# A change to a kernel

A Trainium2 kernel in Tile for eight cores. Each change is traced through the code before it is run; then its result is given, and at the end why.

## The inputs

From the reference program:

~~~python
D_MODEL = 1024
BATCH = 1
SEQ = 2048
DEPTH = 1
HEAD_DIM = 64
RWKV_HEADS = 8
RWKV_WIDTH = RWKV_HEADS * HEAD_DIM
DECAY_LORA = 32
AAA_LORA = 32
ATTN_HEADS = 8
ATTN_WIDTH = ATTN_HEADS * HEAD_DIM
MIX_WIDTH = RWKV_WIDTH + ATTN_WIDTH
Q_RANK = 256
KV_RANK = 128
IDX_HEADS = 4
IDX_DIM = 64
TOPK_MAX = 256
Q_BLOCK = 128
NORM_EPS = 1e-6
LN_EPS = 1e-5
GN_EPS = 64e-5
SHIFT_SIZES = [RWKV_WIDTH, RWKV_WIDTH, RWKV_WIDTH, DECAY_LORA, AAA_LORA]
SHIFT_COLS = sum(SHIFT_SIZES)
IN_SIZES = [SHIFT_COLS, RWKV_WIDTH, Q_RANK, KV_RANK, IDX_DIM, IDX_HEADS, ATTN_WIDTH]
IN_COLS = sum(IN_SIZES)
SHIFT_SPLITS = np.cumsum(SHIFT_SIZES)[:-1].tolist()
IN_SPLITS = np.cumsum(IN_SIZES)[:-1].tolist()
kernel_name = "hymba_rwkv7_dsa_hybrid"
_drawn_inputs = setup_float32
def setup_float32(seed: int = 0) -> dict:
    key = jax.random.key(0)
    ks = jax.random.split(key, 24)
    L = DEPTH
    f32 = jnp.float32
    nrm = lambda k, shape, scale: scale * jax.random.normal(k, shape, f32)
    gain = lambda k, shape: 1.0 + 0.05 * jax.random.normal(k, shape, f32)
    hd = (L, RWKV_HEADS, HEAD_DIM)
    return {
        "x": nrm(ks[0], (BATCH, SEQ, D_MODEL), 1.0),
        "norm_g": gain(ks[1], (L, D_MODEL)),
        "w_in": nrm(ks[2], (L, D_MODEL, IN_COLS), D_MODEL ** -0.5),
        "mu_shift": jax.random.uniform(ks[3], (L, SHIFT_COLS), f32),
        "w0": jax.random.uniform(ks[4], (L, RWKV_WIDTH), f32, -2.0, 2.0),
        "w_up": nrm(ks[5], (L, DECAY_LORA, RWKV_WIDTH), 0.5 * DECAY_LORA ** -0.5),
        "a0": nrm(ks[6], (L, RWKV_WIDTH), 0.5),
        "a_up": nrm(ks[7], (L, AAA_LORA, RWKV_WIDTH), 0.5 * AAA_LORA ** -0.5),
        "k_k": 0.85 + 0.05 * jax.random.normal(ks[8], hd, f32),
        "k_a": gain(ks[9], hd),
        "r_k": nrm(ks[10], hd, 0.1),
        "gn_g": gain(ks[11], hd),
        "gn_b": nrm(ks[12], hd, 0.02),
        "q_norm_g": gain(ks[13], (L, Q_RANK)),
        "kv_norm_g": gain(ks[14], (L, KV_RANK)),
        "w_uq": nrm(ks[15], (L, Q_RANK, ATTN_WIDTH), Q_RANK ** -0.5),
        "w_uk": nrm(ks[16], (L, ATTN_HEADS, KV_RANK, HEAD_DIM), KV_RANK ** -0.5),
        "w_uv": nrm(ks[17], (L, ATTN_HEADS, KV_RANK, HEAD_DIM), KV_RANK ** -0.5),
        "w_qidx": nrm(ks[18], (L, Q_RANK, IDX_HEADS * IDX_DIM), Q_RANK ** -0.5),
        "kidx_g": gain(ks[19], (L, IDX_DIM)),
        "kidx_b": nrm(ks[20], (L, IDX_DIM), 0.02),
        "w_out": nrm(ks[21], (L, MIX_WIDTH, D_MODEL), MIX_WIDTH ** -0.5),
        "final_g": gain(ks[22], (D_MODEL,)),
    }
def setup_float32(seed=0):
    import zlib
    import numpy as np
    out = dict(_drawn_inputs(seed))
    spreads = {}
    factors = {'k_k': 200.0,
     'gn_g': 9.408,
     'gn_b': 24.479,
     'q_norm_g': 6.994,
     'kv_norm_g': 8.0,
     'kidx_g': 7.665,
     'kidx_b': 8.0,
     'w_up': 2.828,
     'k_a': 2.845,
     'r_k': 2.78}
    for name, (base, spread) in spreads.items():
        noise = np.random.default_rng([zlib.crc32(name.encode()), seed]).standard_normal(out[name].shape)
        drawn = base * np.exp(spread * noise) if base else spread * noise
        out[name] = __import__('jax').numpy.asarray(drawn.astype(out[name].dtype))
    for name, factor in factors.items():
        out[name] = (out[name] * factor).astype(out[name].dtype)
    return out
def setup_inputs():
    return {k: jnp.asarray(v).astype(jnp.bfloat16) for k, v in setup_float32(0).items()}
~~~

## The kernel

This version passes the check below. Parts that the changes do not touch are left out, as marked.

~~~python
import math
import concourse.bass as bass
from concourse import mybir
F32 = mybir.dt.float32
I32 = mybir.dt.int32
BF = mybir.dt.bfloat16
H = mybir.dt.float16
AF = mybir.ActivationFunctionType
OP = mybir.AluOpType
AX = mybir.AxisListType
ALL = ("core_a", "core_b", "hbm")
G8 = [list(range(8))]
NIT = 13
DBG = None
def input_shard_spec():
    return {
        "w_up": (None, None, ALL),
        "a_up": (None, None, ALL),
        "w0": (None, ALL),
        "a0": (None, ALL),
        "k_k": (None, ALL, None),
        "k_a": (None, ALL, None),
        "r_k": (None, ALL, None),
        "gn_g": (None, ALL, None),
        "gn_b": (None, ALL, None),
    }
def kernel(tc, ins, outs):
    nc = tc.nc
    V, S, P, G, Q = nc.vector, nc.scalar, nc.tensor, nc.gpsimd, nc.sync
    out = outs[0]
    def dbg(name, ap):
        if DBG is not None:
            t = nc.dram_tensor("dbg_" + name, list(ap.shape), ap.dtype)
            nc.sync.dma_start(out=t[tuple(slice(None) for _ in ap.shape)], in_=ap)
            DBG.append(name)
    def act(o, i, f, **kw):
        return S.activation(out=o, in_=i, func=f, **kw)
    def stt(o, a, s, b, o0, o1, eng=None, **kw):
        return (eng or V).scalar_tensor_tensor(out=o, in0=a, scalar=s, in1=b, op0=o0, op1=o1, **kw)
    def ts(o, a, s1, o0, s2=None, o1=None, eng=None, **kw):
        e = eng or V
        if o1 is None:
            return e.tensor_scalar(out=o, in0=a, scalar1=s1, scalar2=None, op0=o0, **kw)
        return e.tensor_scalar(out=o, in0=a, scalar1=s1, scalar2=s2, op0=o0, op1=o1, **kw)
    def tt(o, a, b, op, eng=None):
        return (eng or V).tensor_tensor(out=o, in0=a, in1=b, op=op)
    def opn(name, **kw):
        cm = tc.sbuf_pool(name=name, bufs=kw.pop("bufs", 1), reuse_waits="tile")
        return cm, cm.__enter__()
    def bcast(dst, src, repeat, pat="R p f -> S p R f", a2a=False):
        with tc.collective(replica_groups=G8, shared_outs=[dst[:]], sems=1) as cc:
            (sem,) = cc.sems
            nd = len(dst.shape) - 2
            names = " ".join("abcd"[:nd])
            d = dst[:].rearrange("p r %s -> p r (%s)" % (names, names)) if nd > 1 else dst[:]
            kw = {"rearrange": pat} if a2a else {"repeat": pat}
            inc = cc.remote_dma_broadcast_einops(d, src, remote_sem=sem, **kw)
            cc.wait_inc(sem, inc, acquire=[dst[:]])
    def a2a_rows(dst, src):
        with tc.collective(replica_groups=G8, shared_outs=[dst[:]], sems=1) as cc:
            (sem,) = cc.sems
            inc = 0
            for g_ in range(2):
                inc += cc.remote_dma_broadcast_einops(dst[:, :, g_, :], src[g_ * 64:(g_ + 1) * 64, :, :, :], remote_sem=sem,
                                                      rearrange="R f S h t -> S (h f) R t")
            cc.wait_inc(sem, inc, acquire=[dst[:]])
    with (
        tc.sbuf_pool(name="c", bufs=1) as C,
# ... lines 69 to 73 left out
    ):
        def dm(dt=F32):
            return PS.tile([128, 512 if dt == F32 else 1024], dt, tag="dm", name="dm")
        def rm(dt=F32):
            return PR.tile([128, 512 if dt == F32 else 1024], dt, tag="rm", name="rm")
        cmS, SP = opn("S")
# ... lines 80 to 84 left out
        xo = C.tile([128, 2, 1024], BF, name="xo")
        Q.dma_start(out=xo[:, 0, :], in_=x[bass.ds(pid * 128, 128), :])
        Q.dma_start(out=xo[:, 1, :], in_=x[bass.ds((pid + 4) % 8 * 128 + 1024, 128), :])
        def wload(lo, hi, name, tag=None):
            t = A.tile([128, 8, 512 if tag else hi - lo], BF, tag=tag or name, name=name)
            Q.dma_start(out=t[:, :, 0:hi - lo], in_=wink[:, :, lo:hi])
            return t
# ... lines 92 to 95 left out
        wuq = A.tile([128, 2, 512], BF, name="wuq")
        Q.dma_start(out=wuq[:], in_=ins["w_uq"][0].rearrange("(k p) c -> p k c", p=128))
        wuk = A.tile([128, 8, 64], BF, name="wuk")
        Q.dma_start(out=wuk[:], in_=ins["w_uk"][0].rearrange("h r d -> r h d"))
        idf = C.tile([128, 128], F32, name="idf")
        V.memset(idf[:], 0.0)
        G.affine_select(out=idf[:], in_=idf[:], compare_op=OP.not_equal, fill=1.0, base=0,
                        pattern=[[-1, 128]], channel_multiplier=1)
        grow = A.tile([128, 1024], BF, name="grow")
        G.dma_start(out=grow[:], in_=ins["norm_g"][0].partition_broadcast(128))
        idh = C.tile([128, 128], H, name="idh")
        V.tensor_copy(out=idh[:], in_=idf[:])
        idb = C.tile([128, 128], BF, name="idb")
        V.tensor_copy(out=idb[:], in_=idf[:])
        gq = A.tile([128, 256], F32, name="gq")
        G.dma_start(out=gq[:], in_=ins["q_norm_g"][0].partition_broadcast(128))
        gkv = A.tile([128, 256], F32, name="gkv")
        G.dma_start(out=gkv[:, 0:128], in_=ins["kv_norm_g"][0].partition_broadcast(128))
        G.dma_start(out=gkv[:, 128:192], in_=ins["kidx_g"][0].partition_broadcast(128))
        G.dma_start(out=gkv[:, 192:256], in_=ins["kidx_b"][0].partition_broadcast(128))
        wqi = A.tile([128, 2, 256], F32, name="wqi")
        G.dma_start(out=wqi[:], in_=ins["w_qidx"][0].rearrange("(k p) c -> p k c", p=128))
        mhalf = C.tile([128, 4], F32, name="mhalf")
        V.memset(mhalf[:], -0.5)
        rows = C.tile([32, 128], BF, name="rows")
        V.memset(rows[:], 0.0)
        wup = C.tile([128, 64], BF, name="wup")
        aup = C.tile([128, 64], BF, name="aup")
# ... lines 124 to 129 left out
        Q.dma_start(out=rows[3:4, :].rearrange("a (h c) -> a h c", h=2), in_=mu[:, 1536:1600].unsqueeze(1).broadcast_to([1, 2, 64]))
# ... lines 131 to 137 left out
        wuv = C.tile([128, 8, 64], BF, name="wuv")
        Q.dma_start(out=wuv[:], in_=ins["w_uv"][0].rearrange("h r d -> r h d"))
        def rsq(dst, src, n, div, eps):
            t = W2.tile([128, 4], F32, tag="rs", name="rs")
            ts(t[:, 0:n], src, 1.0 / div, OP.mult, eps, OP.add)
            tt(dst, t[:, 0:n], mhalf[:, 0:n], OP.pow, eng=G)
        ssq = C.tile([128, 2], F32, name="ssq")
        ro = C.tile([128, 2], F32, name="ro")
        xhT = A.tile([128, 8, 256], H, name="xhT")
        xlT = A.tile([128, 8, 256], H, name="xlT")
        for i in range(2):
            act(W2.tile([128, 1024], BF, tag="bl", name="junk")[:], xo[:, i, :], AF.Square, accum_out=ssq[:, i:i + 1])
            rsq(ro[:, i:i + 1], ssq[:, i:i + 1], 1, 1024.0, 1e-6)
        for i in range(2):
            xn = A.tile([128, 1024], F32, tag="xn", name="xn", bufs=2)
            xh = A.tile([128, 1024], H, tag="xh", name="xh", bufs=2)
            xl = A.tile([128, 1024], H, tag="xl", name="xl", bufs=2)
# ... lines 155 to 162 left out
        po = A.tile([128, 2, 452], F32, name="po")
# ... lines 164 to 170 left out
        ag = C.tile([128, 7, 128], H, name="ag")
# ... lines 172 to 177 left out
        sq4 = C.tile([128, 4], F32, name="sq4")
        rq4 = C.tile([128, 4], F32, name="rq4")
        bst = C.tile([128, 2, 6], F32, name="bst")
        bag = C.tile([128, 2, 2], F32, name="bag")
        rk2 = C.tile([128, 2], F32, name="rk2")
        for i in range(2):
            act(W2.tile([128, 1024], BF, tag="bl", name="junk")[:, 0:256], po[:, i, 0:256], AF.Square, accum_out=sq4[:, i:i + 1])
            act(W2.tile([128, 1024], BF, tag="bl", name="junk")[:, 0:128], po[:, i, 256:384], AF.Square, accum_out=sq4[:, 2 + i:3 + i])
# ... lines 186 to 190 left out
        cq = A.tile([128, 2, 256], F32, name="cq")
        kn = A.tile([128, 2, 64], F32, name="kn")
        k2 = A.tile([128, 2, 128], H, name="k2")
# ... lines 194 to 204 left out
        V.tensor_copy(out=ag[:, 0:4, :], in_=pt[:, 0:512].rearrange("p (a t) -> p a t", a=4))
        ev = C.tile([128, 8, 7, 128], H, name="ev")
        bcast(ev, ag[:].rearrange("p a t -> p (a t)"), True)
        id2 = C.tile([128, 64], BF, name="id2")
        tt(id2[:], idf[:, 0:64], idf[:, 64:128], OP.add)
        m2 = C.tile([128, 128], BF, name="m2")
        ml = C.tile([128, 64], BF, name="ml")
# ... lines 212 to 221 left out
        blk = C.tile([128, 128], BF, name="blk")
# ... lines 223 to 225 left out
        i8 = C.tile([128, 8], F32, name="i8")
        G.iota(i8[:], pattern=[[1, 8]], base=0, channel_multiplier=0, allow_small_or_imprecise_dtypes=True)
        ip = C.tile([128, 1], F32, name="ip")
        G.iota(ip[:], pattern=[[0, 1]], base=0, channel_multiplier=1, allow_small_or_imprecise_dtypes=True)
        pv = V.partition_id()
        pf = C.tile([128, 1], F32, name="pf")
        V.tensor_copy(out=pf[:], in_=i8[:, bass.ds(pv, 1)])
        f1 = C.tile([128, 1], F32, name="f1")
        nf = C.tile([128, 1], F32, name="nf")
        ts(f1[:], pf[:], 3.5, OP.is_lt)
        ts(nf[:], pf[:], 3.5, OP.is_gt)
        tA = C.tile([128, 1], F32, name="tA")
        tB = C.tile([128, 1], F32, name="tB")
        tX = C.tile([128, 1], F32, name="tX")
# ... lines 240 to 243 left out
        tmpc = C.tile([128, 1], F32, name="tmpc")
# ... lines 245 to 248 left out
        tB2 = C.tile([128, 1], F32, name="tB2")
        ts(tB2[:], tB[:], -1024.0, OP.add)
        offX = C.tile([128, 1], F32, name="offX")
# ... lines 252 to 254 left out
        col = C.tile([128, 32], F32, name="col")
        V.tensor_copy(out=col[:], in_=ppb[:, 0:32])
        c1mu = C.tile([128, 4], F32, name="c1mu")
        ts(c1mu[:], col[:, 0:4], -1.0, OP.mult, 1.0, OP.add)
        hw0 = C.tile([128, 2], F32, name="hw0")
        ts(hw0[:], col[:, 4:6], 0.5, OP.mult)
        c1ka = C.tile([128, 1], F32, name="c1ka")
        ts(c1ka[:], col[:, 7:8], -1.0, OP.mult, 1.0, OP.add)
        nkk = C.tile([128, 1], F32, name="nkk")
        ts(nkk[:], col[:, 6:7], -1.0, OP.mult)
        wi = C.tile([128, 2, 4], F32, name="wi")
        sg = C.tile([128, 3, 4], F32, name="sg")
        aw = C.tile([128, 2, 4], F32, name="aw")
# ... lines 268 to 271 left out
        tmp4 = C.tile([128, 4], F32, name="tmp4")
# ... lines 273 to 276 left out
        cqT = A.tile([128, 2, 256], F32, name="cqT")
        cqTh = A.tile([128, 2, 256], H, name="cqTh")
# ... lines 279 to 284 left out
        q2 = A.tile([128, 2, 4, 2, 2, 64], H, name="q2")
        qiT = C.tile([128, 3, 4, 2, 128], H, tag="qiT", name="qiT")
        for i in range(2):
# ... lines 288 to 290 left out
            qs = W2.tile([128, 4, 64], F32, tag="qs", name="qs")
# ... lines 292 to 302 left out
        def blend(dst, a, b, n):
            t = W2.tile([128, 1024], H, tag="bl", name="bl")
            ts(t[:, 0:n], a, nf[:], OP.mult)
            stt(dst, b, f1[:], t[:, 0:n], OP.mult, OP.add)
# ... lines 307 to 309 left out
        wukT = A.tile([128, 4, 128], BF, name="wukT")
# ... lines 311 to 313 left out
        V.tensor_copy(out=wukT[:], in_=pt[:, 0:512].rearrange("p (c r) -> p c r", c=4))
        qT = A.tile([128, 4, 256], H, name="qT")
        for c in range(4):
            mm = dm()
            for kt in range(2):
                P.matmul(mm[:, 0:256], lhsT=wuq[:, kt, c * 128:(c + 1) * 128], rhs=cqTh[:, kt, :], start=(kt == 0), stop=(kt == 1))
            act(qT[:, c, :], mm[:, 0:256], AF.Copy)
        qaT = C.tile([128, 3, 8, 128], H, name="qaT")
        for h in range(8):
            o = (h % 2) * 64
            mm = dm()
            P.matmul(mm[:, 0:256], lhsT=wukT[o:o + 64, h // 2, :], rhs=qT[o:o + 64, h // 2, :], start=True, stop=True)
            act(qaT[:, 0:2, h, :], mm[:, 0:256].rearrange("p (i t) -> p i t", i=2), AF.Copy, scale=0.125)
        blend(qaT[:, 2, :, :].rearrange("p h t -> p (h t)"), qaT[:, 0, :, :].rearrange("p h t -> p (h t)"),
              qaT[:, 1, :, :].rearrange("p h t -> p (h t)"), 1024)
        wga = wload(2564, 3076, "wga", "wA")
        def pairs(ws, dp):
            t = A.tile([128, 8, 2, 2, 64], BF, tag="wx", name="wx", bufs=4)
            for g_, w in enumerate(ws):
                V.tensor_copy(out=t[:, :, :, g_, :], in_=w[:, :, dp * 128:(dp + 1) * 128].rearrange("p k (d f) -> p k d f", d=2))
            return t
        def projs(t):
            mm = rm()
            for d2 in range(2):
                for k in range(8):
                    P.matmul(mm[:, d2 * 256:(d2 + 1) * 256], lhsT=t[:, k, d2, :, :].rearrange("p g f -> p (g f)"),
                             rhs=xhT[:, k, :], start=(k == 0), stop=(k == 7))
            return mm
        with tc.issue_after(last_x.ins):
            wx1 = [pairs((wr, wk), dp) for dp in range(4)]
        wv = wload(1024, 1536, "wv", "wB")
        wg = wload(1600, 2112, "wg", "wC")
        snd1 = A.tile([128, 8, 2, 128], H, name="snd1")
        for dp in range(4):
# ... lines 348 to 351 left out
            else:
                act(o, mm[:], AF.Copy)
        rcv1 = C.tile([128, 8, 2, 128], H, name="rcv1")
        a2a_rows(rcv1, snd1)
        wx2 = [pairs((wv, wg), dp) for dp in range(4)]
        rcv2 = C.tile([128, 8, 2, 128], H, name="rcv2")
        ga = C.tile([128, 4, 256], BF, name="ga")
        def vg_steps():
            snd2 = A.tile([128, 8, 2, 128], H, name="snd2")
            for dp in range(4):
                mm = projs(wx2[dp])
                o = snd2[:, dp * 2:dp * 2 + 2, :, :].rearrange("p a b t -> p (a b t)")
                th = W2.tile([128, 1024], H, tag="bl", name="thg")[:, 0:512]
                act(th[64:128, :], mm[64:128, :], AF.Tanh, scale=0.5)
                act(o[0:64, :], mm[0:64, :], AF.Copy)
                stt(o[64:128, :], th[64:128, :], 1.0, mm[64:128, :], OP.add, OP.mult)
                yield
            a2a_rows(rcv2, snd2)
            for c in range(4):
# ... lines 371 to 373 left out
                th = W2.tile([128, 1024], H, tag="bl", name="thg")[:, 0:512]
                act(th[:, 0:256], mm[:, 0:256], AF.Tanh, scale=0.5)
                stt(ga[:, c, :], th[:, 0:256], 1.0, mm[:, 0:256], OP.add, OP.mult)
                yield
        vg = vg_steps()
        I8 = C.tile([128, 8, 64], BF, name="I8")
        for j in range(8):
            G.tensor_copy(out=I8[:, j, :], in_=id2[:])
        T1 = 1024
        qsel = {0: 0, 1: 1, 2: 1, 3: 1, 4: 2}
        kX = C.tile([128, 2, 4, 128], H, name="kX")
        mb = SP.tile([128, 5, 512], BF, name="mb")
        def keyAP(u, a):
            if u == 0 or u == 1:
                return ev[:, 0:4, 2 * a, :]
            if u == 2:
                return ev[:, 4:8, 2 * a, :]
            if u == 3:
                return ev[:, 4:8, 2 * a + 1, :]
            return kX[:, a, :, :]
        def fl(t, s):
            return t[:, s, :].rearrange("p u n -> p (u n)")
        regs = ((0, slice(0, 1)), (1, slice(1, 4)), (2, slice(4, 5)))
        ikpn = SP.tile([128, 2, 640], F32, tag="Pm", name="ikpn", bufs=2)
        ik = ikpn[:, 0, 0:512]
        G.iota(ik, pattern=[[1, 512]], base=0, channel_multiplier=0, allow_small_or_imprecise_dtypes=True)
        tie = SP.tile([128, 5, 512], F32, tag="sm", name="tie", bufs=2)
        for j, off in enumerate((1.0, 513.0, 1025.0, offX[:])):
            ts(tie[:, j, :], ik, off, OP.add, -1e-30, OP.mult, eng=G)
        SC = SP.tile([128, 5, 512], F32, tag="sm", name="SC", bufs=2)
        mab = C.tile([128, 5], F32, name="mab")
        mabs = C.tile([128, 1], F32, name="mabs")
        pen = {0: tA, 3: tB2, 4: tX}
        tsel = {0: 0, 1: 0, 2: 1, 3: 2, 4: 3}
        tq = C.tile([128, 3], F32, name="tq")
        tm_ = C.tile([128, 3], F32, name="tm_")
        uu = C.tile([128, 3], F32, name="uu")
        Ls = C.tile([128, 3], F32, name="Ls")
        ge0 = C.tile([128, 3], F32, name="ge0")
        on3 = C.tile([128, 3], F32, name="on3")
        V.memset(on3[:], 1.0)
        V.memset(tq[:], 0.0)
        thA = C.tile([128, 1], F32, name="thA")
        ts(thA[:], nf[:], 512.0, OP.mult)
        hf1 = C.tile([128, 1], F32, name="hf1")
        ts(hf1[:], f1[:], -0.5, OP.mult)
        iB = C.tile([128, 1], F32, name="iB")
        ts(iB[:], f1[:], 256.0, OP.mult, -256.0, OP.add)
        gx = C.tile([128, 2], F32, name="gx")
        ts(gx[:, 0:1], f1[:], -1e30, OP.mult)
        ts(gx[:, 1:2], nf[:], -1e30, OP.mult)
        def dsa_steps():
            for u in (0, 1, 2, 3, 4):
                sel = qsel[u]
                if u == 2:
                    for a in range(2):
                        blend(kX[:, a, :, :], ev[:, 4:8, 2 * a, :], ev[:, 0:4, 2 * a + 1, :], 512)
                for h in range(4):
                    mm = dm()
                    for j in range(2):
                        P.matmul(mm[:], lhsT=qiT[:, sel, h, j, :], rhs=keyAP(u, 0), start=(j == 0), stop=(j == 1))
                    rl = W2.tile([128, 512], F32, tag="rl", name="rl")
# ... lines 436 to 439 left out
                if u in pen:
                    pn = ikpn[:, 1, 0:512]
                    ts(pn, ik, pen[u][:], OP.is_gt, -1e30, OP.mult, eng=G)
                    tt(SC[:, u, :], SC[:, u, :], pn, OP.add, eng=G)
            yield "e"
            V.tensor_reduce(out=mabs[:], in_=mab[:], axis=AX.X, op=OP.max)
            ts(mabs[:], mabs[:], 1.01, OP.mult, 1e-20, OP.add)
            jab = SP.tile([128, 5, 512], BF, tag="Pm", name="jab", bufs=2)
            jb = jab[:, 0:3, :].rearrange("p u n -> p (u n)")
            ja = jab[:, 3, :]
            for it in range(NIT):
                c3t = W2.tile([128, 3], F32, tag="c3", name="c3t")
                act(ja, SC[:, 0, :], AF.Sign, scale=-1.0, bias=tq[:, 0:1], accum_out=c3t[:, 0:1])
                act(ja, SC[:, 4, :], AF.Sign, scale=-1.0, bias=tq[:, 2:3], accum_out=c3t[:, 2:3])
                V.tensor_scalar(out=jb, in0=fl(SC, regs[1][1]), scalar1=tq[:, 1:2], scalar2=iB[:], op0=OP.is_ge, op1=OP.add, accum_out=c3t[:, 1:2])
                if it >= 2:
# ... lines 456 to 458 left out
                gA = W2.tile([128, 2], F32, tag="gA", name="gA")
                stt(gA[:, 0:1], c3t[:, 2:3], nf[:], c3t[:, 0:1], OP.mult, OP.add)
                stt(gA[:, 1:2], c3t[:, 2:3], hf1[:], c3t[:, 1:2], OP.mult, OP.add)
                u_o = ge0 if it == 0 else uu
                stt(u_o[:, 0:1], gA[:, 0:1], thA[:], Lu[:, 0:1], OP.is_le, OP.mult)
                stt(u_o[:, 1:2], gA[:, 1:2], 0.0, Lu[:, 1:2], OP.is_ge, OP.mult)
                ts(u_o[:, 2:3], u_o[:, 0:1], nf[:], OP.mult)
                stt(u_o[:, 2:3], u_o[:, 1:2], f1[:], u_o[:, 2:3], OP.mult, OP.add)
                if it == 0:
                    ts(tq[:], on3[:], -1e-26, OP.mult)
                elif it == 1:
                    d10 = C.tile([128, 3], F32, name="d10")
                    n1 = C.tile([128, 3], F32, name="n1")
                    wd = C.tile([128, 3], F32, name="wd")
# ... lines 473 to 485 left out
            lo3 = C.tile([128, 3], F32, name="lo3")
            hi3 = C.tile([128, 3], F32, name="hi3")
            tt(lo3[:], tq[:], Ls[:], OP.subtract)
            tt(hi3[:], tq[:], Ls[:], OP.add)
            thr = C.tile([128, 3], F32, name="thr")
            cH = C.tile([128, 3], F32, name="cH")
            top = C.tile([128, 3, 8], F32, name="top")
            tpc = C.tile([128, 2, 16], F32, name="tpc")
            tp8 = C.tile([128, 2, 8], F32, name="tp8")
            for j, s in regs:
                nn = (s.stop - s.start) * 512
                big = SP.tile([128, 5, 512], F32, tag="sm", name="big", bufs=2)[:].rearrange("p u n -> p (u n)")[:, 0:nn]
# ... lines 498 to 501 left out
            rr = C.tile([128, 2], F32, name="rr")
            stt(rr[:, 0:1], cH[:, 2:3], nf[:], cH[:, 0:1], OP.mult, OP.add)
            stt(rr[:, 1:2], cH[:, 2:3], f1[:], cH[:, 1:2], OP.mult, OP.add)
            ts(rr[:], rr[:], -1.0, OP.mult, 255.0, OP.add)
            oh = C.tile([128, 8], F32, name="oh")
            th2 = C.tile([128, 2], F32, name="th2")
            mk2 = C.tile([128, 2], F32, name="mk2")
# ... lines 509 to 519 left out
            ts(thr[:, 0:2], thr[:, 0:2], -1e29, OP.max)
            tt(thr[:, 2:3], thr[:, 0:1], nf[:], OP.mult)
            stt(thr[:, 2:3], thr[:, 1:2], f1[:], thr[:, 2:3], OP.mult, OP.add)
            for j, s in regs:
                ts(fl(mb, s), fl(SC, s), thr[:, j:j + 1], OP.is_lt, -1e30, OP.mult)
# ... lines 525 to 528 left out
        def adv(g):
            return next(g, "end")
        def region():
            return tc.manual_schedule(engines={P.engine, S.engine, V.engine})
        with region():
            for n_ in range(12):
                adv(dsa)
# ... lines 536 to 540 left out
        def v3(t):
            return t[:].rearrange("p (c t) -> p c t", t=64)
        R = {}
        def rwkv_steps(K):
            def rt(name, dt=H, tag=None):
                return K.tile([128, T1], dt, name=name, tag=tag or name)
            def shift1(nm, src, mj):
                u_ = K.tile([128, 1025], H, tag="u", name="u_", bufs=2)
                o = rt("xs_" + nm)
                ts(u_[:, 1:1025].rearrange("p (r t) -> p r t", r=8), src, col[:, mj:mj + 1], OP.mult)
                Q.dma_start(out=u_[64:128, 512:513], in_=u_[0:64, 1024:1025])
                G.memset(u_[0:64, 0:1], 0.0)
                V.tensor_copy(out=u_[64:128, 0:1], in_=u_[64:128, 1024:1025])
                act(o[:].rearrange("p (r t) -> p r t", r=8), src, AF.Copy, scale=c1mu[:, mj:mj + 1])
                return u_, o
            def shift2(uo):
                tt(uo[1][:], uo[1][:], uo[0][:, 0:1024], OP.add)
                return uo[1]
            a_ = shift1("wa", ev[:, :, 6, :], 3)
            yield "D"
            b_ = shift1("k", rcv1[:, :, 1, :], 1)
# ... lines 562 to 573 left out
            for ch in range(2):
                sl = slice(ch * 512, ch * 512 + 512)
                for lh, rh, bi, dst in ((aup, waS, 1, aT), (wup, Twa, 0, s1)):
                    mm = rm()
                    for hf in range(2):
                        r = slice(hf * 64, hf * 64 + 64)
                        P.matmul(mm[r, :], lhsT=lh[r, :], rhs=rh[r, sl], start=True, stop=True)
                    act(dst[:, sl], mm[:], AF.Tanh, scale=0.5, bias=hw0[:, bi:bi + 1])
                yield "A"
            sqk = rt("sqk", BF)
            act(sqk[:], kS[:], AF.Square, scale=col[:, 6:7])
            yield "D"
            ts(s1[:], s1[:], 1.0, OP.add)
            rst = rt("rst", BF)
            G.memset(rst[:], 1.0)
            G.memset(rst[:].rearrange("p (c t) -> p c t", t=64)[:, :, 0:1], 0.0)
            rn = rt("rn", F32, tag="fR")
            for ch in range(2):
                sl = slice(ch * 512, ch * 512 + 512)
                mm = rm()
                P.matmul(mm[:], lhsT=blk[:], rhs=sqk[:, sl], start=True, stop=True)
                ts(rn[:, sl], mm[:], 1e-24, OP.max, 2.0 ** 30, OP.mult)
            yield "D"
            csum = rt("csum", F32, tag="fC")
            V.tensor_tensor_scan(out=csum[:], data0=rst[:], data1=s1[:], initial=0.0, op0=OP.mult, op1=OP.add)
            yield "A"
            act(rn[:], rn[:], AF.Ln)
            act(rn[:], rn[:], AF.Exp, scale=-0.5, bias=15.0 * math.log(2.0))
            yield "D"
            aTn = rt("aTn", tag="fT")
            ts(aTn[:], aT[:], -0.5, OP.mult, -0.5, OP.add)
            a2 = rt("a2", tag="fT2")
            hka = C.tile([128, 2], F32, name="hka")
# ... lines 607 to 613 left out
            Ep = K.tile([128, 16, 65], BF, name="Ep")
            V.memset(Ep[:, :, 0:1], 1.0)
            c3 = csum[:].rearrange("p (c t) -> p c t", t=64)
            Em = rt("Em", BF)
            act(Em[:], csum[:], AF.Exp, scale=cdec)
            act(Ep[:, :, 1:65], c3, AF.Exp, scale=-cdec)
            Epc = C.tile([128, 16], F32, name="Epc")
            act(Epc[:], c3[:, :, 63], AF.Exp, scale=-cdec)
            PCx = C.tile([128, 32], F32, name="PCx")
            for hf in range(2):
                for par in range(2):
                    src = Epc[hf * 64:hf * 64 + 64, :].rearrange("p (m a) -> p m a", a=2)[:, :, par]
                    dst = PCx[(1 - par) * 64:(1 - par) * 64 + 64, hf * 16:hf * 16 + 16].rearrange("p (m a) -> p m a", a=2)[:, :, par]
                    Q.dma_start(out=dst, in_=src)
            yield "D"
            rkp = rt("rkp", BF)
            tt(rkp[:], rS[:], km[:], OP.mult, eng=G)
            kkn = rt("kkn")
            stt(kkn[:], kS[:], nkk[:], rn[:], OP.mult, OP.mult)
            yield "D"
# ... lines 634 to 638 left out
            AR = K.tile([128, 2, 16, 64], BF, name="AR")
# ... lines 640 to 644 left out
            F = K.tile([128, 16, 128], BF, name="F")
            Vm = K.tile([128, 16, 64], BF, tag="aT", name="Vm")
            Bm = K.tile([128, 16, 64], BF, tag="xs_k", name="Bm")
            Km = K.tile([128, 16, 64], BF, tag="km", name="Km")
            def tmaj(src, dst, dt, idn, eng):
                pt = rm(dt)
                for m in range(8):
                    if src is None:
                        i_ = AR[:, 0, 2 * m:2 * m + 2, :].rearrange("p a t -> p (a t)")
                    else:
                        i_ = src[:, m * 128:(m + 1) * 128]
                    P.transpose(out=pt[:, m * 128:(m + 1) * 128], in_=i_, identity=idn[:])
                o = dst[:, :, 0:64].rearrange("p (h m) f -> p m h f", h=2)
                i_ = pt[:].rearrange("p (m h f) -> p m h f", h=2, f=64)
                if eng == "D":
                    V.tensor_copy(out=o, in_=i_)
                else:
                    act(o, i_, AF.Copy)
            LB = K.tile([128, 16, 2, 64], BF, name="LB")
            KB = K.tile([128, 16, 2, 64], BF, name="KB")
            N1 = K.tile([128, 16, 64], BF, tag="u", name="N1", bufs=2)
            def gram(src, dst, q):
                mm = rm()
                for j in range(4):
                    u = q * 4 + j
                    hf, m = u // 8, u % 8
                    hr = slice(hf * 64, hf * 64 + 64)
                    for par in range(2):
                        c = m * 2 + par
                        P.matmul(mm[par * 64:par * 64 + 64, j * 128:(j + 1) * 128], lhsT=src[hr, c * 64:(c + 1) * 64],
                                 rhs=AR[hr, :, c, :], start=True, stop=True)
                tt(dst[:, q * 4:(q + 1) * 4, :, :].rearrange("p u a t -> p u (a t)"),
                   mm[:].rearrange("p (u x) -> p u x", u=4), m2[:].unsqueeze(1).broadcast_to([128, 4, 128]), OP.mult)
            yield "D"
# ... lines 679 to 714 left out
            XT = K.tile([128, 16, 64], BF, tag="rst", name="XT")
# ... lines 716 to 720 left out
            def vS_():
                return vst["v"]
            for lev in range(5):
# ... lines 724 to 726 left out
                if lev < 4:
                    nT = K.tile([128, 16, 64], BF, tag=("fT", "fT2")[lev % 2], name="nT")
                    batch(lambda q, per, mm: V.tensor_copy(out=nT[:, q * per:(q + 1) * per, :], in_=mm), gN, gT)
                yield "A"
                nN = K.tile([128, 16, 64], BF, tag="u", name="nN", bufs=2)
                batch(lambda q, per, mm: act(nN[:, q * per:(q + 1) * per, :], mm, AF.Copy), gT, gN)
                yield "D"
                if lev == 0:
# ... lines 735 to 739 left out
                nX = K.tile([128, 16, 64], BF, tag=("kkn", "rst")[lev % 2], name="nX")
                batch(lambda q, per, mm: act(nX[:, q * per:(q + 1) * per, :], mm, AF.Copy),
                      lambda u, r, t=nN: t[r, u, :], lambda u, r, t=XT: t[r, u, :],
                      add=lambda q, r, t=XT: t[r, q * 8:(q + 1) * 8, :])
                if lev == 3:
                    batch(lambda q, per, mm: act(F[:, q * per:(q + 1) * per, 64:128], mm, AF.Copy),
                          lambda u, r: KB[r, u, 0, :], lambda u, r: Vm[r, u, :])
                yield "D"
                XT = nX
                curN, curT = nN, nT
            vS = vst["v"]
            WU = K.tile([128, 16, 128], BF, tag="fC", name="WU")
            batch(lambda q, per, mm: act(WU[:, q * per:(q + 1) * per, :], mm, AF.Copy) if q % 2 else
                  V.tensor_copy(out=WU[:, q * per:(q + 1) * per, :], in_=mm),
                  lambda u, r: XT[r, u, :], lambda u, r: F[r, u, :], n=128)
            yield "A"
            GT = K.tile([128, 16, 64], BF, tag="fA", name="GT")
            batch(lambda q, per, mm: act(GT[:, q * per:(q + 1) * per, :], mm, AF.Copy),
                  lambda u, r: WU[r, u, 0:64], lambda u, r: Bm[r, u, :], add=lambda q, r: I8[r, :, :])
            yield "A"
            Qm = K.tile([128, 16, 64], BF, tag="Em", name="Qm")
            for q in range(2):
                mm = rm()
                for par in range(2):
                    r = slice(par * 64, par * 64 + 64)
                    P.matmul(mm[r, :], lhsT=idb[:, q * 64:q * 64 + 64], rhs=AR[:, 1, par::2, :], start=True, stop=False)
                    for j in range(8):
                        u = q * 8 + j
                        P.matmul(mm[r, j * 64:(j + 1) * 64], lhsT=WU[r, u, 0:64], rhs=LB[r, u, 1, :], start=False, stop=(j == 7))
                act(Qm[:, q * 8:(q + 1) * 8, :], mm[:].rearrange("p (u x) -> p u x", u=8), AF.Copy)
            yield "C"
            Mb = K.tile([128, 32, 64], BF, tag="F", name="Mb")
            V.memset(Mb[0:64, 0, :], 0.0)
            for c in range(31):
                hf, cc_ = pos(c)
                hn, cn_ = pos(c + 1)
                m, par = cc_ // 2, cc_ % 2
                u = hf * 8 + m
                r = slice(par * 64, par * 64 + 64)
# ... lines 779 to 781 left out
                P.matmul(pc[r2, 0:64], lhsT=Km[r, u, :], rhs=Vm[r, u, :], start=False, stop=False)
                P.matmul(pc[r2, 0:64], lhsT=GT[r, u, :], rhs=Mb[r, hf * 16 + cc_, :], start=False, stop=True)
                pcc = PCx[r2, hf * 16 + cc_:hf * 16 + cc_ + 1]
                act(Mb[r2, hn * 16 + cn_, :], pc[r2, 0:64], AF.Copy, scale=pcc)
                yield "C"
            R.update(WU=WU, Qm=Qm, Vm=Vm, KB=KB, LB=LB, rkp=rkp, vS=vS, rt=rt, Mb=Mb)
        def pos(c):
            hf, x_ = c // 16, c % 16
            return hf, (x_ if hf == 0 else (x_ + 8) % 16)
        mx = C.tile([128, 8, 5], F32, name="mx")
        nA = C.tile([128, 8], F32, name="nA")
        nX = C.tile([128, 8], F32, name="nX")
        nB = C.tile([128, 8], F32, name="nB")
        fX = C.tile([128, 8], F32, name="fX")
        gb = C.tile([128, 3], F32, name="gb")
        ts(gb[:, 0:1], f1[:], -2e30, OP.mult)
        ts(gb[:, 1:2], nf[:], -2e30, OP.mult)
        ts(gb[:, 2:3], f1[:], -1.0, OP.mult)
        ol = SP.tile([128, 2, 8, 128], H, name="ol")
        rl8 = C.tile([128, 8, 2], F32, name="rl8")
        pX = {}
        def logits(dst, h, u, init):
            mm = dm()
            P.matmul(mm[:], lhsT=qaT[:, qsel[u], h, :], rhs=keyAP(u, 1), start=True, stop=True)
            V.tensor_tensor_reduce(out=dst, in0=mm[:], in1=mb[:, u, :], scale=1.0, scalar=init,
                                   op0=OP.add, op1=OP.max, accum_out=mx[:, h, u:u + 1])
        def flip(srcs, eng):
            pt = PT.tile([128, 1024], H, tag="tp", name="tp")
            pT = SP.tile([128, 1024], H, tag="pT", name="pT", bufs=3)
            for ui, s_ in enumerate(srcs):
                for b in range(4):
                    P.transpose(out=pt[:, (ui * 4 + b) * 128:(ui * 4 + b + 1) * 128], in_=s_[:, b * 128:(b + 1) * 128], identity=idh[:])
            w_ = len(srcs) * 512
            if eng == "A":
                act(pT[:, 0:w_], pt[:, 0:w_], AF.Copy)
            else:
                V.tensor_copy(out=pT[:, 0:w_], in_=pt[:, 0:w_])
            return pT
        def att_A():
            px = C.tile([128, 1536], F32, tag="qiT", name="px")[:, 0:1032].rearrange("p (h c) -> p h c", h=8)
            pX["t"] = px
            def tailA(g, Pm):
                for hh in range(2):
                    h = g * 2 + hh
                    pT = flip([Pm[:, hh * 2, :], Pm[:, hh * 2 + 1, :]], "DA"[hh])
                    yield
                    pov = PO.tile([128, 2, 129], F32, tag="po", name="pov")
                    for i, us in enumerate((((0, 0), (1, 12)), ((1, 16),))):
                        for n_, (j, kb0) in enumerate(us):
                            for b in range(4):
                                P.matmul(pov[:, i, :], lhsT=pT[:, (j * 4 + b) * 128:(j * 4 + b + 1) * 128], rhs=cv[:, kb0 + b, :],
                                         start=(n_ == 0 and b == 0), stop=(n_ == len(us) - 1 and b == 3))
                    yield
                    act(px[:, h, :], pov[:, 1, :], AF.Copy)
                    V.reciprocal(out=rl8[:, h, 0:1], in_=pov[:, 0, 128:129])
                    ts(ol[:, 0, h, :], pov[:, 0, 0:128], rl8[:, h, 0:1], OP.mult)
                    yield
            prev = None
            for g in range(4):
                sm = SP.tile([128, 5, 512], F32, tag="sm", name="sm", bufs=2)
                Pm = SP.tile([128, 5, 512], H, tag="Pm", name="Pm", bufs=2)
                hs = slice(g * 2, g * 2 + 2)
                for hh in range(2):
                    for j, u in enumerate((0, 4)):
                        logits(sm[:, hh * 2 + j, :], g * 2 + hh, u, -3e38)
                        if prev is not None:
                            next(prev, None)
                        yield
                stt(nA[:, hs], mx[:, hs, 4], gb[:, 0:1], mx[:, hs, 0], OP.add, OP.max)
                ts(nX[:, hs], mx[:, hs, 4], gb[:, 2:3], OP.mult)
                ts(nA[:, hs], nA[:, hs], -1.0, OP.mult)
                stt(nX[:, hs], nA[:, hs], nf[:], nX[:, hs], OP.mult, OP.add)
                if prev is not None:
                    for _ in prev:
                        yield
                for hh in range(2):
                    for j, nb_ in enumerate((nA, nX)):
                        h = g * 2 + hh
                        act(Pm[:, hh * 2 + j, :], sm[:, hh * 2 + j, :], AF.Exp, bias=nb_[:, h:h + 1])
                        yield
                prev = tailA(g, Pm)
            for _ in prev:
                yield
        cmE, E = opn("E")
        wo1 = E.tile([128, 8, 1024], BF, name="wo1")
        wo2 = E.tile([128, 4, 1024], BF, name="wo2")
        fg = E.tile([128, 1024], BF, name="fg")
        yaT = E.tile([128, 4, 256], BF, name="yaT")
        cv = E.tile([128, 20, 129], H, name="cv")
        yr = E.tile([128, 8, 128], BF, name="yr")
        cmK, K = opn("K")
        wo = ins["w_out"][0]
        for hf in range(2):
            Q.dma_start(out=wo1[hf * 64:hf * 64 + 64, :, :], in_=wo[0:512, :].rearrange("(h p) c -> p h c", p=64))
        Q.dma_start(out=wo2[:], in_=wo[512:1024, :].rearrange("(h p) c -> p h c", p=128))
        G.dma_start(out=fg[:], in_=ins["final_g"][:].partition_broadcast(128))
        G.memset(cv[:, :, 128:129], 1.0)
        G.tensor_copy(out=cv[:, 0:8, 0:128], in_=ev[:, :, 4, :])
        G.tensor_copy(out=cv[:, 8:12, 0:128], in_=ev[:, 4:8, 5, :])
        ts(cv[:, 12:16, 0:128], ev[:, 4:8, 4, :], nf[:], OP.mult, eng=G)
        ts(cv[:, 16:20, 0:128], ev[:, 0:4, 5, :], f1[:], OP.mult, eng=G)
        ts(cv[:, 12:16, 128:129], cv[:, 12:16, 128:129], nf[:], OP.mult, eng=G)
        ts(cv[:, 16:20, 128:129], cv[:, 16:20, 128:129], f1[:], OP.mult, eng=G)
        with region():
            rw = rwkv_steps(K)
            nd = adv(dsa)
            nr = adv(rw)
            while nd != "end" or nr not in ("end", "C"):
                if nd == "end":
# ... lines 891 to 901 left out
                            nr = adv(rw)
                    nd = adv(dsa)
                else:
                    if nr == "D":
                        nr = adv(rw)
                    nd = adv(dsa)
            for _ in range(8):
                nr = adv(rw)
            at = att_A()
            na = adv(at)
            while nr != "end" or na != "end":
                nr = adv(rw)
                na = adv(at)
        WU, Qm, Vm, KB, LB, rkp, vS, rt, Mb = (R[k_] for k_ in ("WU", "Qm", "Vm", "KB", "LB", "rkp", "vS", "rt", "Mb"))
        yS = rt("yS", F32, tag="fR")
        for par in range(2):
            mm = rm()
            r = slice(par * 64, par * 64 + 64)
            for m in range(8):
                for hf in range(2):
# ... lines 922 to 924 left out
                    P.matmul(o, lhsT=Vm[r, u, :], rhs=KB[r, u, 1, :], start=False, stop=False)
                    P.matmul(o, lhsT=Mb[r, hf * 16 + m * 2 + par, :], rhs=Qm[r, u, :], start=False, stop=True)
            act(yS[:].rearrange("p (m a t) -> p m a t", a=2, t=64)[:, :, par, :], mm[:].rearrange("p (m t) -> p m t", m=8), AF.Copy)
        dbg("yS", yS[:])
        blm = C.tile([128, 128], F32, name="blm")
        ts(blm[:], blk[:], 1.0 / 64.0, OP.mult)
        blmb = C.tile([128, 128], BF, name="blmb")
        ts(blmb[:], blk[:], 1.0 / 64.0, OP.mult)
        rkl = C.tile([128, 128], BF, name="rkl")
# ... lines 934 to 938 left out
        y3 = K.tile([128, 8, 128], BF, tag="xs_r", name="y3")
        gneps = C.tile([128, 1], F32, name="gneps")
        V.memset(gneps[:], 64e-5)
        for ch in range(2):
# ... lines 943 to 948 left out
            P.matmul(mm[:], lhsT=blmb[:], rhs=ysq[:, sl], start=True, stop=True)
            act(rstd[:, sl], mm[:], AF.Ln, bias=gneps[:])
        rsb = rt("rsb", BF, tag="fT")
        act(rsb[:], rstd[:], AF.Exp, scale=-0.5)
        tt(yc[:], yc[:], rsb[:], OP.mult)
        ts(yc[:], yc[:], col[:, 9:10], OP.mult, col[:, 10:11], OP.add)
# ... lines 955 to 964 left out
        cmL, L = opn("L")
        zo = L.tile([128, 2, 1024], F32, name="zo")
        sz = C.tile([128, 2, 2], F32, name="sz")
        rz = C.tile([128, 2], F32, name="rz")
        o2 = out[0]
        def zo_head(i):
            r = slice(i * 64, i * 64 + 64)
            for nh in range(2):
                cs = slice(nh * 512, nh * 512 + 512)
                mm = rm()
                for h in range(8):
                    P.matmul(mm[:], lhsT=yr[r, h, :], rhs=wo1[r, h, cs], start=(h == 0), stop=(h == 7))
                tt(zo[:, i, cs], mm[:], xo[:, i, cs], OP.add)
        def finish(i):
            pt = PT.tile([128, 1024], H, tag="tp", name="tp")
            for h in range(8):
                P.transpose(out=pt[:, h * 128:(h + 1) * 128], in_=ol[:, i, h, :], identity=idh[:])
            olT = SP.tile([128, 1024], H, tag="pT", name="olT", bufs=3)
# ... lines 983 to 990 left out
            ob = L.tile([128, 1024], BF, name="ob%d" % i)
            for nh in range(2):
# ... lines 993 to 997 left out
                act(W2.tile([128, 1024], BF, tag="bl", name="junk")[:, 0:512], zo[:, i, cs], AF.Square, accum_out=sz[:, i, nh:nh + 1])
            t = W2.tile([128, 4], F32, tag="rs", name="rs")
            tt(t[:, 0:1], sz[:, i, 0:1], sz[:, i, 1:2], OP.add)
            rsq(rz[:, i:i + 1], t[:, 0:1], 1, 1024.0, 1e-6)
            stt(ob[:], zo[:, i, :], rz[:, i:i + 1], fg[:], OP.mult, OP.mult)
            fin = L.tile([128, 8, 1024], BF, name="fin%d" % i)
            bcast(fin, ob[:], True)
# ... lines 1005 to 1009 left out
        def exps_B(g):
            Pms = []
            hs = slice(g * 2, g * 2 + 2)
            sms = []
            for hh in range(2):
                h = g * 2 + hh
                sm = L.tile([128, 3, 512], F32, tag="sm3", name="sm3", bufs=3)
                for u in (1, 2, 3):
                    logits(sm[:, u - 1, :], h, u, -3e38 if u == 1 else mx[:, h, u - 1:u])
                sms.append(sm)
            stt(nB[:, hs], mx[:, hs, 4], gb[:, 1:2], mx[:, hs, 3], OP.add, OP.max)
            stt(fX[:, hs], mx[:, hs, 4], gb[:, 1:2], nB[:, hs], OP.add, OP.subtract)
            ts(nB[:, hs], nB[:, hs], -1.0, OP.mult)
            act(fX[:, hs], fX[:, hs], AF.Exp)
            for hh in range(2):
                h = g * 2 + hh
                Pm = SP.tile([128, 5, 512], H, tag="Pm", name="Pm", bufs=2)
                act(Pm[:, 0:3, :], sms[hh][:], AF.Exp, bias=nB[:, h:h + 1])
                Pms.append(Pm)
            return Pms
        def tail_B(g, Pms):
            t0 = flip([Pms[0][:, 0, :], Pms[0][:, 1, :]], "D")
            t1 = flip([Pms[0][:, 2, :], Pms[1][:, 2, :]], "A")
            t2 = flip([Pms[1][:, 0, :], Pms[1][:, 1, :]], "D" if g % 2 else "A")
            pov = PO.tile([128, 2, 129], F32, tag="po", name="pov")
            for hh in range(2):
                h = g * 2 + hh
                a_, o_ = ((t0, 0), (t2, 4))[hh]
                for b in range(12):
                    l_ = a_[:, b * 128:(b + 1) * 128] if b < 8 else t1[:, (o_ + b - 8) * 128:(o_ + b - 7) * 128]
                    P.matmul(pov[:, hh, :], lhsT=l_, rhs=cv[:, b, :], start=(b == 0), stop=(b == 11))
                tmp = W2.tile([128, 129], F32, tag="mrg", name="mrg")
                stt(tmp[:], pX["t"][:, h, :], fX[:, h:h + 1], pov[:, hh, :], OP.mult, OP.add)
                V.reciprocal(out=rl8[:, h, 1:2], in_=tmp[:, 128:129])
                ts(ol[:, 1, h, :], tmp[:, 0:128], rl8[:, h, 1:2], OP.mult)
# ... lines 1045 to 1060 left out
~~~

## The check

Each version is built for the chip and then run in the instruction-level simulator with its race detector on. The run must end, and the outputs must be finite and agree with the reference within bounds. A version can fail by a data race, a semaphore race, a deadlock, NaN or inf, wrong values, a read of memory that it has not written, or a refusal by the build. The simulator fills memory that was never written with NaN and refuses most reads of bytes that still belong to an earlier tile. Tile gives a tile its slot at its first write; tiles of one tag take their slots in the order in which the code first writes them, while other ready work may be reordered; a deadlock over slots is found when the kernel is built.

## Change 1, to the kernel above

~~~diff
--- before.py
+++ after.py
@@ -548,9 +548,9 @@
                 u_ = K.tile([128, 1025], H, tag="u", name="u_", bufs=2)
                 o = rt("xs_" + nm)
                 ts(u_[:, 1:1025].rearrange("p (r t) -> p r t", r=8), src, col[:, mj:mj + 1], OP.mult)
-                Q.dma_start(out=u_[64:128, 512:513], in_=u_[0:64, 1024:1025])
-                G.memset(u_[0:64, 0:1], 0.0)
+                V.memset(u_[0:64, 0:1], 0.0)
                 V.tensor_copy(out=u_[64:128, 0:1], in_=u_[64:128, 1024:1025])
+                V.tensor_copy(out=u_[64:128, 512:513], in_=u_[0:64, 1024:1025])
                 act(o[:].rearrange("p (r t) -> p r t", r=8), src, AF.Copy, scale=c1mu[:, mj:mj + 1])
                 return u_, o
             def shift2(uo):
@@ -586,7 +586,7 @@
             ts(s1[:], s1[:], 1.0, OP.add)
             rst = rt("rst", BF)
             G.memset(rst[:], 1.0)
-            G.memset(rst[:].rearrange("p (c t) -> p c t", t=64)[:, :, 0:1], 0.0)
+            R["rst"] = G.memset(rst[:].rearrange("p (c t) -> p c t", t=64)[:, :, 0:1], 0.0)
             rn = rt("rn", F32, tag="fR")
             for ch in range(2):
                 sl = slice(ch * 512, ch * 512 + 512)
@@ -624,7 +624,7 @@
                 for par in range(2):
                     src = Epc[hf * 64:hf * 64 + 64, :].rearrange("p (m a) -> p m a", a=2)[:, :, par]
                     dst = PCx[(1 - par) * 64:(1 - par) * 64 + 64, hf * 16:hf * 16 + 16].rearrange("p (m a) -> p m a", a=2)[:, :, par]
-                    Q.dma_start(out=dst, in_=src)
+                    V.tensor_copy(out=dst, in_=src)
             yield "D"
             rkp = rt("rkp", BF)
             tt(rkp[:], rS[:], km[:], OP.mult, eng=G)
@@ -769,7 +769,7 @@
                 act(Qm[:, q * 8:(q + 1) * 8, :], mm[:].rearrange("p (u x) -> p u x", u=8), AF.Copy)
             yield "C"
             Mb = K.tile([128, 32, 64], BF, tag="F", name="Mb")
-            V.memset(Mb[0:64, 0, :], 0.0)
+            act(Mb[0:64, 0, :], I8[0:64, 0, :], AF.Copy, scale=0.0)
             for c in range(31):
                 hf, cc_ = pos(c)
                 hn, cn_ = pos(c + 1)
@@ -874,14 +874,6 @@
         for hf in range(2):
             Q.dma_start(out=wo1[hf * 64:hf * 64 + 64, :, :], in_=wo[0:512, :].rearrange("(h p) c -> p h c", p=64))
         Q.dma_start(out=wo2[:], in_=wo[512:1024, :].rearrange("(h p) c -> p h c", p=128))
-        G.dma_start(out=fg[:], in_=ins["final_g"][:].partition_broadcast(128))
-        G.memset(cv[:, :, 128:129], 1.0)
-        G.tensor_copy(out=cv[:, 0:8, 0:128], in_=ev[:, :, 4, :])
-        G.tensor_copy(out=cv[:, 8:12, 0:128], in_=ev[:, 4:8, 5, :])
-        ts(cv[:, 12:16, 0:128], ev[:, 4:8, 4, :], nf[:], OP.mult, eng=G)
-        ts(cv[:, 16:20, 0:128], ev[:, 0:4, 5, :], f1[:], OP.mult, eng=G)
-        ts(cv[:, 12:16, 128:129], cv[:, 12:16, 128:129], nf[:], OP.mult, eng=G)
-        ts(cv[:, 16:20, 128:129], cv[:, 16:20, 128:129], f1[:], OP.mult, eng=G)
         with region():
             rw = rwkv_steps(K)
             nd = adv(dsa)
@@ -905,13 +897,22 @@
                     if nr == "D":
                         nr = adv(rw)
                     nd = adv(dsa)
-            for _ in range(8):
+            for _ in range(25):
                 nr = adv(rw)
             at = att_A()
             na = adv(at)
             while nr != "end" or na != "end":
                 nr = adv(rw)
                 na = adv(at)
+        with tc.issue_after(R["rst"].ins):
+            G.dma_start(out=fg[:], in_=ins["final_g"][:].partition_broadcast(128))
+            G.memset(cv[:, :, 128:129], 1.0)
+            G.tensor_copy(out=cv[:, 0:8, 0:128], in_=ev[:, :, 4, :])
+            G.tensor_copy(out=cv[:, 8:12, 0:128], in_=ev[:, 4:8, 5, :])
+            ts(cv[:, 12:16, 0:128], ev[:, 4:8, 4, :], nf[:], OP.mult, eng=G)
+            ts(cv[:, 16:20, 0:128], ev[:, 0:4, 5, :], f1[:], OP.mult, eng=G)
+            ts(cv[:, 12:16, 128:129], cv[:, 12:16, 128:129], nf[:], OP.mult, eng=G)
+            ts(cv[:, 16:20, 128:129], cv[:, 16:20, 128:129], f1[:], OP.mult, eng=G)
         WU, Qm, Vm, KB, LB, rkp, vS, rt, Mb = (R[k_] for k_ in ("WU", "Qm", "Vm", "KB", "LB", "rkp", "vS", "rt", "Mb"))
         yS = rt("yS", F32, tag="fR")
         for par in range(2):
@@ -1013,7 +1014,7 @@
             sms = []
             for hh in range(2):
                 h = g * 2 + hh
-                sm = L.tile([128, 3, 512], F32, tag="sm3", name="sm3", bufs=3)
+                sm = SP.tile([128, 5, 512], F32, tag="sm", name="sm", bufs=2)
                 for u in (1, 2, 3):
                     logits(sm[:, u - 1, :], h, u, -3e38 if u == 1 else mx[:, h, u - 1:u])
                 sms.append(sm)
@@ -1024,7 +1025,7 @@
             for hh in range(2):
                 h = g * 2 + hh
                 Pm = SP.tile([128, 5, 512], H, tag="Pm", name="Pm", bufs=2)
-                act(Pm[:, 0:3, :], sms[hh][:], AF.Exp, bias=nB[:, h:h + 1])
+                act(Pm[:, 0:3, :], sms[hh][:, 0:3, :], AF.Exp, bias=nB[:, h:h + 1])
                 Pms.append(Pm)
             return Pms
         def tail_B(g, Pms):
~~~

### Trace

1. Hunks, in order.
 - `shift1`: a cross-half DMA into `u_[64:128, 512:513]` becomes a VectorE copy, and `u_[0:64, 0:1]` is zeroed on VectorE instead of GpSimd.
 - `rst`: the second memset's handle is kept as `R["rst"]`.
 - `PCx`: four DMAs become four VectorE copies.
 - `Mb[0:64, 0, :]`: the VectorE memset becomes a ScalarE copy of `I8[0:64, 0, :]` with scale 0.0.
 - Eight GpSimd-queue items (load of `fg`, seven writes of `cv`) leave their place before `with region():`.
 - The warm-up advance of `rw` goes from 8 to 25.
 - The eight items reappear after that region, under `tc.issue_after(R["rst"].ins)`.
 - `exps_B` takes `sm` from pool `SP`, tag "sm" (2 slots, `[128, 5, 512]` F32) instead of `L`, tag "sm3" (3 slots), and the Exp reads `[:, 0:3, :]`.

2. `shift1`. `ts(u_[:, 1:1025]...)` writes columns 1 to 1024 on all 128 partitions. The memset writes column 0 of partitions 0–63, and the first copy writes column 0 of partitions 64–127 from column 1024 of the same partitions. The new copy writes column 512 of the upper half from column 1024 of the lower half. Does anything read column 512 of the upper half between the `ts` and the copy? The first copy reads column 1024 only, so no. Each `[64, 1]` operand lies in SBUF and starts at partition 0 or 64. The Trainium skill's VectorE page tracks the start quadrant of input and output separately and warns about two SBUF inputs in different quadrants; this copy has one input, so that hang form does not apply. The same-engine read-after-write hazard on that page is covered because Tile generates the semaphores for tracked accesses.

3. `R["rst"]`. `R = {}` stands before `rwkv_steps`; the generator stores the handle, and the later `R.update(WU=...)` leaves that key alone. By the time `issue_after` is reached, `nr` has become "end", so the key exists. `.ins` is used on a handle already in `with tc.issue_after(last_x.ins)`.

4. `PCx`. `act(Epc[:], c3[:, :, 63], ...)` on ScalarE writes `Epc` first. For `hf=0, par=0` the source is `Epc[0:64]` at even columns, 8 of them, and the destination is `PCx[64:128, 0:16]` at even columns, 8 of them. For `hf=1, par=1` the source is partitions 64–127 at odd columns, and the destination is `PCx[0:64, 16:32]` at odd columns. Shapes agree, each copy has one input, and the reader `scale=pcc` comes in the later chain. This closes.

5. `Mb`. `I8` is filled by eight `G.tensor_copy(out=I8[:, j, :], in_=id2[:])` before the region. `id2` is a sum of identity halves, so its values are 0 or 1, and scale 0.0 gives a finite zero. `Mb` takes the slot of tag "F" at this write; the printed reader of `F` (the `WU` batch) comes earlier in the code. Some uses of `F` are in lines left out.

6. The count 25. The chain yields "C" once after `Qm` and then once per trip of `range(31)`, so 25 advances leave trips to run alongside attention. A finished generator answers "end" through `next(g, "end")`, so no count can raise. Only interleaving changes.

7. The moved `cv` block. Who now writes `cv` before `att_A` reads it? `cv = E.tile([128, 20, 129], H, name="cv")` is a declaration only. Every printed write of it (`G.memset(cv[:, :, 128:129], 1.0)`, the two copies, the four `ts`) is among the eight moved items.

8. Running the region by hand. `at = att_A()` is advanced once, then `while nr != "end" or na != "end"` advances until attention is exhausted.
 - In group g=0, `prev` is None; four `logits` and four Exps are issued, then `prev = tailA(0, Pm)`.
 - In g=1, after the first `logits`, `next(prev, None)` issues `flip`. After the second, it issues the `pov` matmuls, the first being `P.matmul(pov[:, 0, :], lhsT=pT[:, 0:128], rhs=cv[:, 0, :], start=True...)`. Blocks 0–3, 12–15 and 16–19 are read for each head.
 - Group g=3's tail is drained by the closing `for _ in prev: yield`.

 So all 8 heads × 12 matmuls reading `cv` are traced inside the loop, before `with tc.issue_after(...)` is entered.

9. Could the scheduler still put the writes first? Tile records dependencies from the access history in the order traced. A read traced first followed by a write is a write-after-read: the GpSimd writes wait for the matmuls, not the reverse. `issue_after` adds only an edge from the `rst` memset to the GpSimd items and orders nothing on TensorE. Moreover `cv` gets its slot at its first write, so these matmuls read a tile with no slot yet and no data. The question stays open against the kernel: no printed line writes `cv` earlier. The left-out lines 891–901 sit in the preceding loop and are unchanged by the diff; before the change the writes were the moved ones.

10. `fg`. Its printed reader is `stt(ob[:], ..., fg[:], ...)` in `finish`, defined later in the code, so the move leaves it written first. `tail_B` also reads `cv`, after the moved writes, so that part would be sound.

11. `exps_B`. Two `sm` tiles per group fit two slots of tag "sm". Each is released once its Exp has run, and the Exp is issued inside the same call, so the next group's pair can follow. 512 × 4 × 5 = 10240 bytes per slot already existed, and `L` shrinks. `logits` writes indices 0 to 2 and the Exp reads `0:3`, so nothing unwritten is read here. The calls in the left-out lines do not change that.

12. Weighing. Steps 2–6, 10 and 11 show no fault. Step 8 is certain on every schedule: attention's first `pov` matmul uses `rhs=cv[:, 0, :]` with no earlier write. The expected first failure is a read of unwritten memory. A refusal by the build over the slotless tile, or NaN, would be other faces of the same fault and are less likely as the recorded form.

Verdict before the run: it reads memory that it has not written, or goes out of bounds (chance of passing: 3 in 100).

### Result

The version read memory that it had not written, or went out of bounds.

~~~text
concourse.bass_interp.WorkerFailure: Worker process crashed during simulation: 1 (exit code 1), 2 (exit code 1), 3 (exit code 1), 4 (exit code 1), 5 (exit code 1), 6 (exit code 1), 7 (exit code 1), 8 (exit code 1)
Worker 1 raised RuntimeError: Attempt to read data for sbuf tensor cv_922 (id: 160) accessed memory that's potentially conflicting with
- grow_140 (line 104, id: 14)
(The other workers' errors are in this exception's `raised`, and on stderr.)
~~~

## Trying a fix

Steps 8 and 9 found this fault. `cv_922` is attention's `rhs=cv[:, 0, :]` operand. Its seven writes are traced only after the loop, so its bytes still belong to `grow_140` (line 104, `norm_g`). The writes must be traced before `att_A`, but after `R["rst"]` exists.

~~~diff
--- before.py
+++ after.py
@@ -900,4 +900,13 @@
             for _ in range(25):
                 nr = adv(rw)
+            with tc.issue_after(R["rst"].ins):
+                G.dma_start(out=fg[:], in_=ins["final_g"][:].partition_broadcast(128))
+                G.memset(cv[:, :, 128:129], 1.0)
+                G.tensor_copy(out=cv[:, 0:8, 0:128], in_=ev[:, :, 4, :])
+                G.tensor_copy(out=cv[:, 8:12, 0:128], in_=ev[:, 4:8, 5, :])
+                ts(cv[:, 12:16, 0:128], ev[:, 4:8, 4, :], nf[:], OP.mult, eng=G)
+                ts(cv[:, 16:20, 0:128], ev[:, 0:4, 5, :], f1[:], OP.mult, eng=G)
+                ts(cv[:, 12:16, 128:129], cv[:, 12:16, 128:129], nf[:], OP.mult, eng=G)
+                ts(cv[:, 16:20, 128:129], cv[:, 16:20, 128:129], f1[:], OP.mult, eng=G)
             at = att_A()
             na = adv(at)
@@ -905,13 +914,4 @@
                 nr = adv(rw)
                 na = adv(at)
-        with tc.issue_after(R["rst"].ins):
-            G.dma_start(out=fg[:], in_=ins["final_g"][:].partition_broadcast(128))
-            G.memset(cv[:, :, 128:129], 1.0)
-            G.tensor_copy(out=cv[:, 0:8, 0:128], in_=ev[:, :, 4, :])
-            G.tensor_copy(out=cv[:, 8:12, 0:128], in_=ev[:, 4:8, 5, :])
-            ts(cv[:, 12:16, 0:128], ev[:, 4:8, 4, :], nf[:], OP.mult, eng=G)
-            ts(cv[:, 16:20, 0:128], ev[:, 0:4, 5, :], f1[:], OP.mult, eng=G)
-            ts(cv[:, 12:16, 128:129], cv[:, 12:16, 128:129], nf[:], OP.mult, eng=G)
-            ts(cv[:, 16:20, 128:129], cv[:, 16:20, 128:129], f1[:], OP.mult, eng=G)
         WU, Qm, Vm, KB, LB, rkp, vS, rt, Mb = (R[k_] for k_ in ("WU", "Qm", "Vm", "KB", "LB", "rkp", "vS", "rt", "Mb"))
         yS = rt("yS", F32, tag="fR")
~~~

Every `cv` read is now traced after the writes, so the `pov` matmuls wait for GpSimd and `cv` takes its bytes after the last use of `grow`. `R["rst"]` exists, since the chain has reached "C". The region fixes only the order of TensorE, ScalarE and VectorE, and GpSimd work already stands in it. The risks are `issue_after` inside the region, and a fault in the `sm` slots or the new VectorE copies that the first failure hid. Space totals do not change. Chance of passing: 85 in 100.

The patched version passed the check.

The run confirms that the build accepts `issue_after` inside the region and that the other hunks pass together; none was tested alone, and the patched version was not run on a chip. The patch cures the fault: the writes come before `att_A` and still after the `rst` memset. It gives up only the block's place behind attention in the trace. The forecast's "must be traced before `att_A`" is stricter than the rule: the writes need only be traced before attention's first `cv` read, in group g=1. The forecast's "Every `cv` read" rests partly on left-out lines 891–901. No other printed place needs mending.

## Why change 1 failed

The deciding rule comes from the stated behaviour of Tile: a tile gets its slot at its first write, and dependencies follow the order in which accesses are traced. Before the change, the seven writes stood ahead of `with region():`, so each matmul of `tailA` waited for those of them that fill the block it reads. On a chip (not run) the first attention products would use whatever lay in those bytes, so the numbers would be wrong there too.

The trace in hindsight. The forecast was right. Steps 7 to 9 decided it. Step 8's count of 12 matmuls per head holds: 3 pairs times 4 blocks, over 8 heads. Step 11's slot figure, 5 × 512 × 4 = 10240 bytes, holds as well. The result settles the question left open in step 9, since the read met another tile's bytes. The patched version keeps the other hunks (the VectorE copies, the handle in `R["rst"]`, the `Mb` zeroing, the 25 advances, tag "sm" in `exps_B`), which agrees with steps 2 to 6 and 11. It also keeps `fg` loaded ahead of `finish`, as in step 10. Steps 5 and 11 leaned partly on left-out lines.

To carry over. When a block of writes is moved past a region that traces other work, list every tile it fills and find that tile's first read in program order, generators included; an ordering edge such as `issue_after` does not make an earlier-traced read wait for a later-traced write.
